# A change to a kernel

A Trainium2 kernel in Tile. Each change is traced through the code before it is run; then its result is given, and at the end why.

## The inputs

From the reference program:

~~~python
D_MODEL = 2048
BATCH = 1
SEQ = 1024
DEPTH = 1
ATTN_HEAD_DIM = 64
ATTN_WIDTH = D_MODEL // 2
ATTN_HEADS = ATTN_WIDTH // ATTN_HEAD_DIM
ATTN_KV_HEADS = ATTN_HEADS // 4
ATTN_GROUP = ATTN_HEADS // ATTN_KV_HEADS
ATTN_KV_COLS = ATTN_KV_HEADS * ATTN_HEAD_DIM
WINDOW = 128
BLOCK = 128
HALO = -(-WINDOW // BLOCK)
N_BUCKETS = 32
MAX_DISTANCE = 128
RET_WIDTH = D_MODEL - ATTN_WIDTH
RET_HEADS = 8
RET_VAL_DIM = RET_WIDTH // RET_HEADS
RET_KEY_DIM = RET_VAL_DIM // 2
RET_QK_COLS = RET_HEADS * RET_KEY_DIM
CHUNK = 128
ROPE_BASE = 10000.0
MIX_WIDTH = ATTN_WIDTH + RET_WIDTH
SPLIT_SIZES = (ATTN_WIDTH, ATTN_KV_COLS, ATTN_KV_COLS, ATTN_WIDTH,
               RET_QK_COLS, RET_QK_COLS, RET_WIDTH, RET_WIDTH)
IN_WIDTH = sum(SPLIT_SIZES)
EPS = 1e-6
kernel_name = 'hymba_swa_retention_block'
_drawn_inputs = setup_inputs
def setup_inputs(seed: int = 0) -> dict:
    key = jax.random.key(seed)
    ks = jax.random.split(key, 12)
    f32 = jnp.float32
    x = jax.random.normal(ks[0], (BATCH, SEQ, D_MODEL), f32)
    norm_w = 1.0 + 0.02 * jax.random.normal(ks[1], (DEPTH, D_MODEL), f32)
    w_in = jax.random.normal(ks[2], (DEPTH, D_MODEL, IN_WIDTH), f32) * D_MODEL ** -0.5
    attn_sink = 0.5 * jax.random.normal(ks[3], (DEPTH, ATTN_HEADS), f32)
    rel_bias = 0.1 * jax.random.normal(ks[4], (N_BUCKETS, ATTN_HEADS), f32)
    attn_out_norm_w = 1.0 + 0.02 * jax.random.normal(ks[5], (DEPTH, ATTN_WIDTH), f32)
    scales = jnp.log(2.0 ** (5.0 + jnp.arange(RET_HEADS, dtype=f32)) - 1.0)
    ret_decay_fwd = scales[None] + 0.05 * jax.random.normal(ks[6], (DEPTH, RET_HEADS), f32)
    ret_decay_bwd = scales[None] + 0.05 * jax.random.normal(ks[7], (DEPTH, RET_HEADS), f32)
    ret_gn_w = 1.0 + 0.02 * jax.random.normal(ks[8], (DEPTH, RET_WIDTH), f32)
    w_out = jax.random.normal(ks[9], (DEPTH, MIX_WIDTH, D_MODEL), f32) * MIX_WIDTH ** -0.5
    final_norm_w = 1.0 + 0.02 * jax.random.normal(ks[10], (D_MODEL,), f32)
    return {'x': x, 'norm_w': norm_w, 'w_in': w_in, 'attn_sink': attn_sink,
            'rel_bias': rel_bias, 'attn_out_norm_w': attn_out_norm_w,
            'ret_decay_fwd': ret_decay_fwd, 'ret_decay_bwd': ret_decay_bwd,
            'ret_gn_w': ret_gn_w, 'w_out': w_out, 'final_norm_w': final_norm_w}
def setup_inputs(seed=0):
    import zlib
    import numpy as np
    out = dict(_drawn_inputs(seed))
    spreads = {}
    factors = {'attn_sink': 8.0, 'attn_out_norm_w': 7.398, 'ret_gn_w': 8.0, 'final_norm_w': 2.863}
    for name, (base, spread) in spreads.items():
        noise = np.random.default_rng([zlib.crc32(name.encode()), seed]).standard_normal(out[name].shape)
        drawn = base * np.exp(spread * noise) if base else spread * noise
        out[name] = __import__('jax').numpy.asarray(drawn.astype(out[name].dtype))
    for name, factor in factors.items():
        out[name] = (out[name] * factor).astype(out[name].dtype)
    return out
~~~

## The kernel

This version passes the check below. Parts that the changes do not touch are left out, as marked.

~~~python
from collections import deque
from contextlib import ExitStack
import concourse.bass as bass
import concourse.tile as tile
from concourse import mybir
from concourse._compat import with_exitstack
from concourse.masks import make_identity
F32 = mybir.dt.float32
F32R = mybir.dt.float32r
AF = mybir.ActivationFunctionType
ALU = mybir.AluOpType
PSUM = bass.MemoryType.PSUM
DRAM = bass.MemoryType.DRAM
S, D, E = 1024, 2048, 5632
NK = D // 128
NT = S // 128
EPS = 1e-6
ATT, RET = 0, 1024
NT2 = 6
STD = [("ka", 0), ("va", 0), ("qa", 0), ("qa", 1), ("qa", 2), ("qa", 3)]
FAST = [("qk", 0), ("vr", 0), ("gr", 0), ("qk", 1), ("ga", 0), ("vr", 1), ("gr", 1), ("ga", 1)]
FAST += [("qk", 2), ("vr", 2), ("ga", 2), ("gr", 2), ("qk", 3), ("vr", 3), ("ga", 3), ("gr", 3)]
HALF = [[[0, 1, 2, 3], [8, 9, 10, 11]], [[4, 5, 6, 7], [12, 13, 14, 15]]]
PLACE = {kk: (half, y, j) for half in range(2) for y in range(2) for j, kk in enumerate(HALF[half][y])}
NO = 16
NS, NF = len(STD), len(FAST)
W_STD = 8 * NS
W_ALL = W_STD + 4 * NF
@with_exitstack
def hybrid_block(ctx: ExitStack, tc: tile.TileContext, a: dict, out: bass.AP):
    nc = tc.nc
    ctx.enter_context(tc.manual_schedule(engines={mybir.EngineType.Pool}))
    V, A, G, T, SP = nc.vector, nc.scalar, nc.gpsimd, nc.tensor, nc.sync
    dram = ctx.enter_context(tc.tile_pool(name="dram", bufs=1, space=DRAM))
    gd = dram.tile([2048, S], F32, name="gd")
    md = dram.tile([2048, S], F32, name="md")
    mpd = dram.tile([8, 128, 2, S], F32, name="mpd")
    kd = dram.tile([256, S], F32, name="kd")
    vd = dram.tile([4, 128, 8, 64], F32, name="vd")
    br = dram.tile([16, 512], F32, name="br")
    bd = dram.tile([16, 128, 512], F32, name="bd")
    dd = dram.tile([8, 128, 128], F32, name="dd")
    qdd = dram.tile([4, 128, 2, 128], F32, name="qdd")
    rbd = dram.tile([128, S], F32, name="rbd")
    qsd = dram.tile([8, 2, 128, S], F32, name="qsd")
    cd = dram.tile([28, 128, 512], F32, name="cd")
    xd = dram.tile([16, 128, 512], F32, name="xd")
    yd = dram.tile([NF, 4, 128, 512], F32, name="yd")
    xm = dram.tile([2, 2, 8, 128, 512], F32, name="xm")
    wc = dram.tile([4, 28, 128, 512], F32, name="wc")
    yo = dram.tile([8, 4, 128, 512], F32, name="yo")
    rqk = dram.tile([4, 2, 128, S], F32, name="rqk")
    vrd = dram.tile([4, 128, 8, 256], F32, name="vrd")
    cp = ctx.enter_context(tc.tile_pool(name="const", bufs=1))
    hp = ctx.enter_context(tc.tile_pool(name="h", bufs=1))
    wp = ctx.enter_context(tc.tile_pool(name="w", bufs=1))
    com = ctx.enter_context(tc.tile_pool(name="com", bufs=1))
    ps = ctx.enter_context(tc.tile_pool(name="ps", bufs=1, space=PSUM))
    ph_ctx = ctx.enter_context(ExitStack())
    stp = ph_ctx.enter_context(tc.tile_pool(name="start", bufs=1))
    cnt = [0]
    phase = [stp]
    def nm(p):
        cnt[0] += 1
        return f"{p}{cnt[0]}"
    rows = {}
    def new_row(r, dt=F32R):
        rows[r] = hp.tile([128, 1024], dt, tag=f"h{r}", name=nm(f"h{r}_"), bufs=1)
        return rows[r]
    ident = cp.tile([128, 128], F32, name="ident")
    nw = cp.tile([128, NK], F32, name="nw")
    ew = cp.tile([128, 16], F32, name="ew")
    nsink = cp.tile([128, 16], F32, name="nsink")
    sink = cp.tile([128, 16], F32, name="sink")
    kdec = cp.tile([128, 16], F32, name="kdec")
    cdec = cp.tile([128, 16], F32, name="cdec")
    rcol = cp.tile([128, 8], F32, name="rcol")
    mhalf = cp.tile([128, 8], F32, name="mhalf")
    ones = cp.tile([128, 2], F32, name="ones")
    pend, given, serial = deque(), {}, {}
    def out_of(pool, shape, dt, tag, bufs):
        n = given[tag] = given.get(tag, -1) + 1
        last = max((k for k, x in enumerate(pend) if x[2][0] == tag and x[2][1] <= n - bufs), default=-1)
        for _ in range(last + 1):
            pend.popleft()[1]()
        t = pool.tile(shape, dt, tag=tag, name=nm(tag + "_"), bufs=bufs)
        serial[t.name] = (tag, n)
        return t
    def store(dst, src, t, then=None, delay=7):
        def go():
            SP.dma_start(dst, src)
            if then is not None:
                then()
        pend.append((pt[0] + delay, go, serial[t.name]))
    def store_now(dst, src, then=None):
        A.dma_start(dst, src)
        if then is not None:
            then()
    def held(t, bufs):
        tag, n = serial[t.name]
        return t
    def flush(everything=False):
        while pend and (everything or pend[0][0] <= pt[0]):
            pend.popleft()[1]()
    def t2(dt=F32):
        return out_of(com, [128, 512], dt, "t2", NT2)
    def et_(tag):
        return out_of(com, [128, 512], F32, tag, 3 if tag == "e2" else 2)
    def rt(dt):
        return wp.tile([128, 512], dt, tag="r", name=nm("r"), bufs=8)
    def wpair(i):
        return w_high(), w_low()
    def w_high():
        return wp.tile([128, 512], F32R, tag="wh", name=nm("wh"), bufs=3)
    def w_low():
        return wp.tile([128, 512], F32R, tag="wl", name=nm("wl"), bufs=3)
    def small(k, tag, bufs=1):
        return phase[0].tile([128, k], F32, tag=tag, name=nm(tag), bufs=bufs)
    def psum(tag, bufs):
        return ps.tile([128, 512], F32, tag=tag, name=nm("ps" + tag), bufs=bufs)
    def pS():
        return psum("ST", 3)
    def pT():
        return psum("ST", 3)
    def pO():
        return psum("O", 1)
    def pM():
        return [psum("Ma", 2), psum("Ma", 2), psum("Mb", 2), psum("Mb", 2)]
    def tt(eng, o, x, y, op):
        eng.tensor_tensor(o, x, y, op)
    def stt(eng, o, x, s, y, op0, op1):
        eng.scalar_tensor_tensor(o, x, s, y, op0, op1)
    def split(o_hi, o_lo, x, eng=None):
        A.copy(o_hi, x)
        tt(eng or V, o_lo, x, o_hi.bitcast(F32), ALU.subtract)
    def rsqrt_small(v, k, tag, bufs=1):
        y = small(k, tag + "y", bufs)
        t = small(k, tag + "t", bufs)
        tt(G, y, v, mhalf[:, :k], ALU.pow)
        newton(t, v, y)
        return y, t
    def newton(t, v, y):
        tt(V, t, v, y, ALU.mult)
        tt(V, t, t, y, ALU.mult)
        V.tensor_scalar(t, t, -0.5, 1.5, ALU.mult, ALU.add)
    def col_to_rows(col, dst):
        for h in range(2):
            p = pS()
            for i in range(4):
# ... lines 150 to 157 left out
                )
            A.copy(dst[h], p)
    wraw, wsp = {}, {}
    n_w = [W_STD]
    def w_src(i):
        if i >= W_STD:
            return a["w_half"][i - W_STD]
        u, j = divmod(i, 8)
        return a["w_in"][8 * u + (j + 7) % 8 if u == NS - 1 else i]
    def w_load(i):
        if i < n_w[0] and i not in wraw and i not in wsp:
            if i < W_STD:
                r = et_("e11")
            else:
                r = rt(F32)
            SP.dma_start(r, w_src(i))
            wraw[i] = r
    def w_split(i):
        if i < n_w[0] and i not in wsp:
            hi, lo = wpair(i)
            split(hi, lo, wraw.pop(i), G)
            wsp[i] = (hi, lo)
    jobs, aux, post = deque(), deque(), deque()
    step = [0]
    done = set()
    def pump(queue, n):
        while queue and n > 0:
            g, wait = queue[0]
            if wait is not None:
# ... lines 187 to 214 left out
    def drain(queue, until):
        while until not in done:
            if not queue:
                flush(True)
                if until is None or until in done:
                    return
            g, _ = queue[0]
            try:
                queue[0] = (g, next(g))
            except StopIteration:
                queue.popleft()
    xraw, xrest = {}, {}
    def t4():
        return out_of(stp, [128, 1024], F32, "t4", 5)
    def x_load(k):
        if k < NK:
            xraw[k] = t4()
            if k:
                SP.dma_start(xraw[k], a["xT"][k])
            else:
                for z in range(2):
                    SP.dma_start(xraw[k][:, 512 * z : 512 * z + 512], a["xT"][k][:, 512 * z : 512 * z + 512])
    def hx(k, part, c0, c1):
        if k < 14:
            return rows[2 * k + part][:, c0:c1]
        z = c0 // 512
        return xrest[k, part, z][:, c0 - 512 * z : c1 - 512 * z]
    def x_split(k):
        if k < NK:
            r = xraw.pop(k)
            n = nw[:, k : k + 1]
            if k >= 14:
                for z in range(2):
                    for part in range(2):
                        xrest[k, part, z] = rt(F32R)
            for z in (0, 512) if k == 0 or k >= 14 else (0,):
                z1 = z + 512 if k == 0 or k >= 14 else 1024
                hi, lo, x = hx(k, 0, z, z1), hx(k, 1, z, z1), r[:, z:z1]
                if k:
                    A.activation(hi, x, AF.Copy, scale=n)
                else:
                    V.tensor_scalar(hi, x, n, None, ALU.mult)
                stt(V, lo, x, n, hi.bitcast(F32), ALU.mult, ALU.subtract)
    rb = []
    def setup():
        make_identity(nc, ident)
        SP.dma_start(ew, a["ew"])
        sb = a["attn_sink"]
        SP.dma_start(sink, bass.AP(tensor=sb.tensor, offset=sb.offset, ap=[[0, 128], [1, 16]]))
        G.memset(mhalf, -0.5)
        V.tensor_scalar(nsink, sink, -1.0, None, ALU.mult)
        yield
    def bias_rows():
        oh = t2()
        SP.dma_start(oh[0:33, :], a["onehot"])
        ra = small(16, "ra")
# ... lines 271 to 274 left out
        T.matmul(p[:16, :], ra[0:33, :], oh[0:33, :], start=True, stop=True)
        bt = t2()
        V.tensor_copy(bt[:16, :], p[:16, :])
        store(br, bt[:16, :], bt, lambda: done.add("rows"), 1)
        yield
    def bias_copies(g):
        yield ready("rows")
        for h in range(4 * g, 4 * g + 4):
            r = t2()
            b0 = br[h : h + 1, 0:512]
            SP.dma_start(r, bass.AP(tensor=b0.tensor, offset=b0.offset, ap=[[0, 128], [1, 512]]))
            yield
            yield
            store(bd[h], r, r, (lambda: done.add(("bias", g))) if h % 4 == 3 else None, 9)
            yield
    def sumsq():
        ssq = small(16, "ssq")
        tiles = {}
# ... lines 293 to 310 left out
        for _ in range(7):
            yield
        rb.extend(et_("e12") for _ in range(2))
        col_to_rows(rcol, rb)
        done.add("rb")
        apace[0] = 2.7
        yield
    def decay():
# ... lines 319 to 345 left out
        V.tensor_scalar(lg, dc, 0.0, None, ALU.min)
        tt(V, lg, lg, acc, ALU.subtract)
        yield
        A.activation(cdec, lg[:, :16], AF.Exp, scale=128.0)
# ... lines 350 to 357 left out
        for h in range(8):
            t = t2()
            o = t[:, 0:128]
            V.tensor_scalar(o, ab[:, 0:128], lg[:, h : h + 1], None, ALU.mult)
            stt(V, o, ab[:, 128:256], lg[:, 8 + h : 9 + h], o, ALU.mult, ALU.add)
            A.activation(o, o, AF.Exp)
            V.tensor_scalar(o, o, 0.125, None, ALU.mult)
            store(dd[h], o, t)
            if h % 2:
                yield
        for p in range(4):
            t = t2()
            o = t[:, 0:256]
            A.activation(o[:, 0:128], ab[:, 256:384], AF.Exp, scale=lg[:, 16 + p : 17 + p])
            A.activation(o[:, 128:256], ab[:, 384:512], AF.Exp, scale=lg[:, 20 + p : 21 + p])
            store(qdd[p], o.rearrange("p (d i) -> p d i", d=2), t, (lambda: done.add("decay")) if p == 3 else None)
            if p % 2:
                yield
    def combine():
        loaded = {}
        def load(j):
            loaded[j] = [t4() for _ in range(2)]
            for y in range(2):
                SP.dma_start(loaded[j][y], a["xT"][4 * y + j])
        load(0)
        yield
        load(1)
        yield
        for j in range(4):
            b = []
            for y in range(2):
                k = 4 * y + j
                for z in range(2):
                    b.append(loaded[j][y][:, 512 * z : 512 * z + 512])
                    stt(V, b[-1], b[-1], nw[:, k : k + 1], rb[z], ALU.mult, ALU.mult)
                yield
            b11, b12, b21, b22 = b
            for p, x, y in ((0, b11, 0), (6, b22, 1), (1, b21, 1)):
                store(cd[4 * p + j], x, loaded[j][y])
            def less(p, x, y):
                c = out_of(stp, [128, 512], F32, "crow", 8)
                tt(V, c, x, y, ALU.subtract)
                store(cd[4 * p + j], c, c)
                return c
            c1 = less(3, b12, b11)
            yield
            c2 = less(2, b22, c1)
            yield
            less(4, b22, b12)
            yield
            less(5, b21, c2)
            if j + 2 < 4:
                load(j + 2)
            yield
    def normalise_rest():
        loaded = {}
        for i in range(8 + 2):
            if i < 8:
                loaded[i] = t4()
                SP.dma_start(loaded[i], a["xT"][8 + i])
            yield
            if i >= 2:
                x = loaded.pop(i - 2)
                for z in range(2):
                    y = x[:, 512 * z : 512 * z + 512]
                    stt(V, y, y, nw[:, 6 + i : 7 + i], rb[z], ALU.mult, ALU.mult)
                    store(xd[2 * (i - 2) + z], y, x)
                yield
    def k_post(tiles):
        while "rb" not in done:
            yield
        for b, t in enumerate(tiles):
            et, hf = b // 2, b % 2
            stt(V, t, t, 0.125, rb[hf], ALU.mult, ALU.mult)
            store(kd[128 * et : 128 * et + 128, 512 * hf : 512 * hf + 512], t, t)
            yield
    def q_post(i, tiles):
        for b, t in enumerate(tiles):
            et, hf = b // 2, b % 2
            for part in range(2):
                x = t2(F32R)
                if part == 0:
                    A.copy(x, t)
                    hi = x
                else:
                    tt(V, x, t, hi.bitcast(F32), ALU.subtract)
                last = (lambda: done.add(("qa", i))) if b == 3 and part else None
                store(qsd[2 * i + et, part, :, 512 * hf : 512 * hf + 512], x.bitcast(F32), x, last, 10)
            yield
    acc = [None]
    def attn_job(g):
        att = phase[0]
        def k4(dt):
            return att.tile([128, 1024], dt, tag="k4", name=nm("k4_"), bufs=3)
        kh, kl, vs = k4(F32R), k4(F32R), k4(F32R)
        bias, qj, P, PT, st = {}, {}, {}, {}, {}
        def load_bias(h):
            bias[h] = att.tile([128, 384], F32, tag="bias", name=nm("bias"), bufs=3)
            b0 = bd[4 * g + h : 4 * g + h + 1, 0:1, 127:128]
            SP.dma_start(bias[h], bass.AP(tensor=b0.tensor, offset=b0.offset, ap=[[511, 128], [1, 384]]))
        def q_load(b2):
            pr, n = divmod(2 * b2, 8)
            q = att.tile([128, 2, 256], F32R, tag="qj", name=nm("qj"), bufs=2)
            for part in range(2):
                src = qsd[2 * g + pr, part, :, 128 * n : 128 * n + 256]
                SP.dma_start(q[64 * part : 64 * part + 64].bitcast(F32), src.rearrange("(c d) t -> d c t", c=2))
            qj[b2] = q
        load_bias(0)
        load_bias(1)
        q_load(0)
        for d2 in range(2):
            SP.dma_start(kl[64 * d2 : 64 * d2 + 64, :].bitcast(F32), kd[64 * g : 64 * g + 64, :])
        vs3 = vs.rearrange("p (t d) -> p t d", d=128)
        SP.dma_start(vs3[:, :, 64:128].bitcast(F32), vd[g])
        for _ in range(4):
            yield
        vr3 = vs3[:, :, 64:128].bitcast(F32)
        for hf in range(2):
            sl = slice(512 * hf, 512 * hf + 512)
            A.copy(kh[:, sl], kl[:, sl].bitcast(F32))
        A.copy(vs3[:, :, 0:64], vr3)
        yield
        for hf in range(2):
            sl = slice(512 * hf, 512 * hf + 512)
            tt(V, kl[:, sl], kl[:, sl].bitcast(F32), kh[:, sl].bitcast(F32), ALU.subtract)
        tt(V, vs3[:, :, 64:128], vr3, vs3[:, :, 0:64].bitcast(F32), ALU.subtract)
        def normalise(b):
            n = b % 8
            W = 128 * (min(n + 2, 8) - max(n - 1, 0))
            sums = st.pop(b)[1]
            V.reciprocal(sums, sums)
            x, y = P[2 * b], P[2 * b + 1]
            V.tensor_scalar(x[:, :W], x[:, :W], sums[:, 0:1], None, ALU.mult)
            A.activation(y[:, :W], y[:, :W], AF.Copy, scale=sums[:, 1:2])
        yield
        for t in range(32 + 8):
            if t >= 6 and t % 2 == 0 and (t - 6) // 2 < 16:
                b = (t - 6) // 2
                pr, n = divmod(b, 8)
                m0, m1 = max(n - 1, 0), min(n + 2, 8)
                hi, lo = PT.pop(b)
                o = pO()
                for i in range(m1 - m0):
                    T.matmul(o[:, :256], vs3[:, m0 + i, :], hi[:, i, :, :], start=(i == 0), stop=False)
                    T.matmul(o[:, :256], vs3[:, m0 + i, :], lo[:, i, :, :], start=False, stop=(i == m1 - m0 - 1))
                u = out_of(att, [128, 2, 128], F32, "u", 2)
                A.copy(u.rearrange("p h q -> p (h q)"), o[:, :256])
                last = (lambda: done.add(("attn", g))) if b == 15 else None
                store_now(mpd[2 * g + pr, :, :, 128 * n : 128 * n + 128], u, last)
            if t >= 4 and t - 4 < 32:
                j = t - 4
# ... lines 509 to 516 left out
                if c == 0:
                    PT[b] = tuple(
                        att.tile([128, 3, 2, 128], F32R, tag=w, name=nm(w), bufs=1) for w in ("PTh", "PTl")
                    )
                hi, lo = PT[b]
                p3 = p.rearrange("p (k q) -> p k q", q=128)[:, :nk, :]
                A.copy(hi[:, :nk, c, :], p3)
                tt(V, lo[:, :nk, c, :], p3, hi[:, :nk, c, :].bitcast(F32), ALU.subtract)
            if t < 32:
                b, c = divmod(t, 2)
# ... lines 527 to 537 left out
                x = att.tile([128, 388], F32, tag="P", name=nm("P"), bufs=4)
# ... lines 539 to 546 left out
                )
                if c == 0 and b:
                    normalise(b - 1)
                if t in (4, 16):
                    load_bias(2 if t == 4 else 3)
                if t % 4 == 1 and t + 3 < 32:
                    q_load(t // 4 + 1)
            if t == 32:
                normalise(15)
            yield
    def attn_sum(g):
        for _ in range(5):
            yield
        for kk in (2 * g, 2 * g + 1):
            for hf in range(2):
                sl = slice(512 * hf, 512 * hf + 512)
                x, y = t2(), t2()
                for part, z in ((0, x), (1, y)):
                    SP.dma_start(z, mpd[kk, 64 * part : 64 * part + 64, :, sl].rearrange("d h t -> (d h) t"))
                for _ in range(6):
                    yield
                tt(V, x, x, y, ALU.add)
                last = (lambda: done.add(("sum", g))) if kk % 2 and hf else None
                store(md[128 * kk : 128 * kk + 128, sl], x, x, last, 12)
                if kk:
                    A.activation(y, x, AF.Square)
# ... lines 573 to 576 left out
    def attn_norm():
# ... lines 578 to 587 left out
        for _ in range(5):
            yield
        rA = phase[0].tile([128, 1024], F32, tag="k4", name="rA", bufs=3)
        col_to_rows(y, [rA[:, 0:512], rA[:, 512:1024]])
        SP.dma_start(rbd, rA)
        done.add("attn_norm")
        yield
    def mixed(kk, hf):
        half, y, j = PLACE[kk]
        return xm[half, y, 4 * hf : 4 * hf + 4, :, 128 * j : 128 * j + 128].rearrange("b p t -> p b t")
    fetched = {}
    def ret_job(p):
        rp = phase[0]
        def r4(tag):
            return rp.tile([128, 1024], F32, tag=tag, name=nm(tag), bufs=1)
        def fetch(p, which):
# ... lines 604 to 606 left out
            if which == "rk":
# ... lines 608 to 610 left out
                t["dt"] = rp.tile([128, 2, 128], F32, tag="dt", name=nm("dt"))
                SP.dma_start(t["dt"], dd[2 * p : 2 * p + 2].rearrange("h j i -> j h i"))
                t["qd"] = rp.tile([128, 2, 128], F32, tag="qd", name=nm("qd"))
                SP.dma_start(t["qd"], qdd[p])
            else:
                t["vt"] = rp.tile([128, 8, 256], F32, tag="vt", name=nm("vt"))
# ... lines 617 to 623 left out
        def ahead(which):
            if p < 3 and ("qk", p + 1) in done and (which == "rk" or ("vr", p + 1) in done):
                fetch(p + 1, which)
        kT, SD, ST, QS, O = {}, {}, {}, {}, {}
        kcol = kdec.rearrange("p (d h) -> p h d", d=2)[:, 2 * p : 2 * p + 2, :]
        def k_tr(h):
            q = pT()
            for c in range(4):
                T.transpose(q[:, 128 * c : 128 * c + 128], rk[:, 512 * h + 128 * c : 512 * h + 128 * c + 128], ident)
            kT[h] = r4("kT")
            dst = kT[h].rearrange("p (c a d x) -> p c a d x", c=4, a=2, d=2)
            src = q.rearrange("p (c a x) -> p c a x", c=4, a=2)
            for ah in range(2):
                for d in range(2):
                    A.activation(dst[:, :, ah, d, :], src[:, :, ah, :], AF.Copy, scale=kcol[:, ah, d : d + 1])
        def s_t(ah, h):
# ... lines 640 to 646 left out
            sd = rp.tile([128, 4, 128], F32, tag="sd", name=nm("sd"), bufs=2)
            SD[ah, h] = sd
            return lambda: tt(
                V, sd, q.rearrange("p (c i) -> p c i", c=4), dt[:, ah : ah + 1, :].to_broadcast([128, 4, 128]), ALU.mult
            )
        def vsl(c8, ah):
            return vt[:, c8, 128 * ah : 128 * ah + 128]
        def kv(ah, h):
            q = pS()
            k4 = kT[h].rearrange("p (c a x) -> p c a x", c=4, a=2)
            for c in range(4):
                T.matmul(
                    q[:, 128 * c : 128 * c + 128], k4[:, c, ah, :], vsl(4 * h + c, ah),
                    start=(c == 0), stop=True, skip_group_check=True,
                )
            return lambda: scan(ah, h, q)
        def scan(ah, h, q):
            if h == 0:
# ... lines 665 to 683 left out
        def q_dec(ah, h):
            x = rp.tile([128, 512], F32, tag="qs", name=nm("qs"))
            src = rq[64 * ah : 64 * ah + 64, 512 * h : 512 * h + 512].rearrange("p (c i) -> p c i", c=4)
            for d in range(2):
                tt(G if d else V, x[64 * d : 64 * d + 64, :].rearrange("p (c i) -> p c i", c=4), src,
                   qd[64 * ah : 64 * ah + 64, d : d + 1, :].to_broadcast([64, 4, 128]), ALU.mult)
            QS[ah, h] = x
        def o_mm(ah, h, part):
            if part == 0:
                O[ah, h] = pO()
            o = O[ah, h]
            for c in (0, 1) if part == 0 else (2, 3):
                n = 4 * h + c
                T.matmul(o[:, 128 * c : 128 * c + 128], SD[ah, h][:, c, :], vsl(n, ah),
# ... lines 698 to 700 left out
            if part == 1:
                on = rp.tile([128, 4, 128], F32, tag="on", name=nm("on"), bufs=2)
                A.copy(on.rearrange("p c d -> p (c d)"), o)
                return lambda: spread(ah, h, on)
        def spread(ah, h, on):
            if True:
# ... lines 707 to 717 left out
        def o_fin(ah, h):
            on, mv2, v, y = O[ah, h]
            t = small(4, "bnt", 2)
            newton(t, v, y)
            tt(V, y, y, t, ALU.mult)
            stt(V, t, mv2[:, :, 0], -1.0, y, ALU.mult, ALU.mult)
            O[ah, h] = (on, t, y)
        def o_norm(ah, h):
            on, t, y = O[ah, h]
            for c in range(4):
                A.activation(on[:, c, :], on[:, c, :], AF.Identity, bias=t[:, c : c + 1], scale=y[:, c : c + 1])
            assert ("gr", p) in done
            e0 = RET + 128 * (2 * p + ah)
            so = t2()
            SP.dma_start(so, gd[e0 : e0 + 128, 512 * h : 512 * h + 512])
            O[ah, h] = (on, so)
        def o_tr(ah, h):
            on, so = O.pop((ah, h))
            q = pT()
            for c in range(4):
                T.transpose(q[:, 128 * c : 128 * c + 128], on[:, c, :], ident)
            e0 = RET + 128 * (2 * p + ah)
            last = (lambda: done.add(("ret", p))) if (ah, h) == (1, 1) else None
            def gated():
                kk = 8 + 2 * p + ah
                stt(V, so, so, ew[:, kk : kk + 1], q, ALU.mult, ALU.mult)
                store(mixed(8 + 2 * p + ah, h), so.rearrange("p (b t) -> p b t", b=4), so, last)
            return gated
        now = []
# ... lines 747 to 797 left out
    def spare(n):
        return rows[16 + n // 2][:, 512 * (n % 2) : 512 * (n % 2) + 512]
    def planned(plan):
        t0 = pt[0]
        for at, _, f, args in sorted(((x[0], n, x[1], x[2:]) for n, x in enumerate(plan)), key=lambda x: x[:2]):
            if pt[0] < t0 + at:
                yield lambda: pt[0] >= t0 + at
            f(*args)
        yield
    def attention_rows(i):
        for n in range(4):
            x = gated[i, n] = spare(16 + (4 * i + n) % 6)
            kk, hf = 2 * i + n // 2, n % 2
            SP.dma_start(x, md[128 * kk : 128 * kk + 128, 512 * hf : 512 * hf + 512])
    gated = {}
    def attention_gates(i, tiles):
        plan = []
        def silu(t):
            A.activation(t, t, AF.Silu)
        def keep(kk, hf, x):
            SP.dma_start(mixed(kk, hf), x.rearrange("p (b t) -> p b t", b=4))
            done.add(("mix", kk, hf))
        for n, t in enumerate(tiles):
            kk, hf, x = 2 * i + n // 2, n % 2, gated[i, n]
# ... lines 822 to 828 left out
    def w_row(st, y, z, j):
        return a["w_out"][((2 * st + y) * 2 + z) * 4 + j]
    def w_copies():
        plan = []
        for n in range(48):
            st, k = divmod(n, 12)
            p, j = (0, 1, 6)[k // 4], k % 4
            plan.append((8 * n, SP.dma_start, wc[st, 4 * p + j], w_row(st, p != 0, p == 6, j)))
        yield from planned(plan)
    def w_combine():
        plan = []
        def load(st, j, x, n):
            SP.dma_start(x[n], w_row(st, n // 2, n % 2, j))
        def less(x, n, m):
            tt(G, x[m], x[n], x[m], ALU.subtract)
        def less_to(x, n, m):
            tt(G, x[n], x[n], x[m], ALU.subtract)
        def keep(st, p, j, x):
            SP.dma_start(wc[st, 4 * p + j], x)
# ... lines 848 to 859 left out
        yield from planned(plan)
        done.add("wc")
    def evac(u, b, p, st):
        kind, i = STD[u]
        hf = b % 2
        d = t2()
        if kind == "va":
            for z in range(2):
# ... lines 868 to 873 left out
            for z in range(2):
                store(
                    vd[:, :, 2 * b + z, :].rearrange("g p d -> p g d"),
                    d[:, 256 * z : 256 * z + 256].rearrange("p (g d) -> p g d", g=4), d,
                )
        elif kind == "ka":
            (V.tensor_copy if b % 2 else A.copy)(d, p)
        else:
            tt(V, d, p, rb[hf], ALU.mult)
        st.append(d)
    todo, parts, rgap, rnext = deque(), deque(), [2.4], [0]
    def row_load(key, r, src):
        lo = new_row(r)[:, 512:1024].bitcast(F32)
        SP.dma_start(lo, src)
    def row_high(key, r, src):
        A.copy(rows[r][:, 0:512], rows[r][:, 512:1024].bitcast(F32))
    def row_low(key, r, src):
        hi, lo = rows[r][:, 0:512], rows[r][:, 512:1024]
        tt(V, lo, lo.bitcast(F32), hi.bitcast(F32), ALU.subtract)
        done.add(key)
    def rows_tick():
        if todo and pt[0] >= max(todo[0][0], rnext[0]):
            rnext[0] = max(rnext[0], pt[0] - 1) + rgap[0]
            x = todo.popleft()[1:]
            row_load(*x)
            parts.append((pt[0] + 10, row_high, *x))
        for n in range(2):
            if parts and pt[0] >= parts[0][0]:
                _, f, *x = parts.popleft()
                f(*x)
                if f is row_high:
                    parts.append((pt[0] + 2, row_low, *x))
                    at = sorted(parts, key=lambda y: y[0])
                    parts.clear()
                    parts.extend(at)
    def rows_done(keys):
        for key in keys:
            while key not in done:
                if todo:
                    todo[0] = (0, *todo[0][1:])
                rnext[0] = 0
                if parts:
                    parts[0] = (0, *parts[0][1:])
                rows_tick()
# ... lines 918 to 927 left out
    G.memset(ones, 1.0)
    A.copy(ones[:, 0:1], ones[:, 1:2])
    w_split(0)
    x_split(0)
# ... lines 932 to 940 left out
    def ready(*names):
        return lambda: all(n in done for n in names)
    def attention(g):
        if g == 1:
            pace[0] = 2.45
        yield ready(("qa", g), ("bias", g), "att")
        yield from attn_job(g)
    def after(gen, *names):
        yield ready(*names)
        assert all(n in done for n in names), names
        yield from gen
    for g in range(4):
# ... lines 953 to 956 left out
    def raw_room(q, which):
        if q < top[0]:
            for x in which:
                raws[q, x] = rt(F32)
    def raw_load(q, x):
        if q < NF:
            SP.dma_start(raws[q, x], a["w_fast"][q, x])
        elif q < top[0]:
            o = q - NF
            drain(jobs, ("ret", 1 if o < 8 else 3))
            assert all(("mix", kk, hf) in done for kk in (range(8) if o >= 8 else range(4)) for hf in range(2))
            SP.dma_start(raws[q, x], xm[o // 8, x % 2, 2 * (o % 4) + x // 2])
    def prep_sums(q, part):
        if not 0 <= q < top[0]:
            return
        eng = G
        if part == 0:
            sums[q] = rt(F32)
            tt(eng, raws[q, 0], raws[q, 0], raws[q, 2], ALU.subtract)
            tt(eng, sums[q], raws[q, 3], raws[q, 0], ALU.subtract)
        elif part == 1:
            tt(eng, raws[q, 2], raws[q, 2], raws[q, 3], ALU.add)
        else:
            tt(eng, sums[q], raws[q, 1], sums[q], ALU.subtract)
    def prep(q, p):
        src = {0: 0, 1: 1, 3: 2, 4: 0, 5: 3}.get(p)
        src = sums[q] if src is None else raws[q, src]
        hi, lo = wpair(q)
        split(hi, lo, src, G)
        ready_w[q, p] = (hi, lo)
    def place(q, p, j):
        return (4 * p if q < NF else (16, 20, 0, 4, 8, 24, 12)[p]) + j
    def multiply(q, p, between):
# ... lines 990 to 993 left out
        for j in range(4):
            ws = slice(128 * j, 128 * j + 128)
            r = place(q, p, j)
            hh, hl = rows[r][:, 0:512], rows[r][:, 512:1024]
            T.matmul(bank, wh[:, ws], hh, start=(j == 0 and p in (0, 1, 3)), stop=False, skip_group_check=True)
            T.matmul(bank, wh[:, ws], hl, start=False, stop=False, skip_group_check=True)
            T.matmul(bank, wl[:, ws], hh, start=False, stop=(j == 3), skip_group_check=True)
# ... lines 1001 to 1003 left out
    later, slot = deque(), [0]
    def lag(n, f):
        later.append((slot[0] + n, f))
    def run_later(everything=False):
        for _ in range(len(later)):
            at, f = later.popleft()
            if everything or at <= slot[0]:
                f()
            else:
                later.append((at, f))
    def quarter(b):
        return et_(("e11", "e12", "e2", "e2")[b])
    def partial(q, b):
        if (q, b) not in outs:
            outs[q, b] = quarter(b)
        return outs[q, b]
    def collect(q, p):
        ba, bb, bc = (banks.get((q, c)) for c in "abc")
        def take(b, bank):
            A.copy(partial(q, b), bank)
        def more(b, bank):
            tt(V, outs[q, b], bank, outs[q, b], ALU.add)
            deliver(q, b)
# ... lines 1027 to 1041 left out
    def deliver(q, b):
        t = outs.pop((q, b))
        if b == 2:
            store_now(yd[q, b], t)
        else:
            store(yd[q, b], t, t, None, 12)
    def slot_list(lo, hi):
        r = []
        for q in range(lo, hi + 1):
            for qq, p in ((q, 0), (q, 1), (q - 1, 6), (q, 2), (q - 1, 5), (q, 3), (q, 4)):
                if lo <= qq < hi:
                    r.append((qq, p))
        return r
    slots = slot_list(0, NF)
    LAST = NF - 1
    def gate_post(kind, i, tiles):
        yield
        yield
        for b, t in enumerate(tiles):
            et, hf = b // 2, b % 2
            A.activation(t, t, AF.Silu)
            c = (0 if kind == "ga" else 8) + 2 * i + et
            store_now(gd[128 * c : 128 * c + 128, 512 * hf : 512 * hf + 512], t)
            yield
            yield
        for _ in range(3 if i == 3 else 6):
            yield
        done.add((kind, i))
    def rope_post(i, tiles):
        for hf in range(2):
            sl = slice(512 * hf, 512 * hf + 512)
            cs, sn = t2(), t2()
            SP.dma_start(cs, a["cos"][:, sl])
            SP.dma_start(sn, a["sin"][:, sl])
            for _ in range(5):
                yield
            for et in range(2):
                t, sh = tiles[2 * et + hf], t2()
                V.stream_shuffle(sh, t, [z ^ 1 for z in range(32)])
                tt(G, t, t, cs, ALU.mult)
# ... lines 1082 to 1084 left out
                tt(V, t, t, sh, ALU.add)
                store(rqk[i, et, :, sl], t, t, (lambda: done.add(("qk", i))) if hf and et else None, 4)
                yield
    def value_post(i, tiles):
        yield
        yield
        for b, t in enumerate(tiles):
            et, hf = b // 2, b % 2
            p = pT()
            for c in range(4):
                T.transpose(p[:, 128 * c : 128 * c + 128], t[:, 128 * c : 128 * c + 128], ident)
            o = t2()
            A.copy(o, p)
            store_now(vrd[i, :, 4 * hf : 4 * hf + 4, 128 * et : 128 * et + 128], o.rearrange("p (c e) -> p c e", c=4))
            yield
            yield
        done.add(("vr", i))
    for u, (kind, i) in enumerate(STD):
        if u == 2:
            drain(aux, "rows")
        plain = [pS(), pS(), pT(), pO()] if u in (2, 4) else pM()
        st = []
        last_u = u == NS - 1
        for pos in range(NK):
# ... lines 1109 to 1117 left out
            if last_u and pos == 0:
# ... lines 1119 to 1121 left out
                phase[0] = ph_ctx.enter_context(tc.tile_pool(name="att", bufs=1, reuse_waits="tile"))
                acc[0] = phase[0].tile([128, 1024], F32, tag="acc", name="acc")
                done.add("att")
                for g in range(1, 4):
                    aux.append((bias_copies(g), None))
                for g in range(4):
                    aux.append((after(attn_sum(g), ("attn", g)), None))
                apace[0] = 3.0
            if last_u and pos == 0:
                for r in [*range(20), *range(24, 28), *range(20, 24)]:
                    todo.append((pt[0] + 4 * (r // 2 + 3) + 1, ("c", r), r, cd[r]))
            if last_u and pos == 7:
                raw_room(0, (2, 0, 3, 1))
                for x in (0, 2, 3, 1):
                    raw_load(0, x)
            elif last_u and pos == 13:
                prep_sums(0, 0)
                prep_sums(0, 1)
            elif last_u and pos in (12, 14):
                prep(*slots[pos // 2 - 6])
            wh, wl = wsp[wi]
            first, last = pos == 0, pos == NK - 1
            for b in range(4):
                p = plain[b]
                if kind == "va":
                    for z in range(2):
# ... lines 1148 to 1150 left out
                        po = p[:, 256 * z : 256 * z + 256]
                        T.matmul(po, hh, wh[:, ws], start=first and z == 0, stop=False, skip_group_check=True)
                        T.matmul(po, hh, wl[:, ws], start=False, stop=False, skip_group_check=True)
                        T.matmul(po, hl, wh[:, ws], start=False, stop=last, skip_group_check=True)
                else:
                    et, hf = b // 2, b % 2
                    ws = slice(256 * kk + 128 * et, 256 * kk + 128 * et + 128)
                    hh, hl = hx(k, 0, 512 * hf, 512 * hf + 512), hx(k, 1, 512 * hf, 512 * hf + 512)
                    T.matmul(p, wh[:, ws], hh, start=first, stop=False)
                    T.matmul(p, wh[:, ws], hl, start=False, stop=False)
                    T.matmul(p, wl[:, ws], hh, start=False, stop=last)
                if last:
                    if u >= 1:
                        drain(aux, "rb")
# ... lines 1165 to 1168 left out
        if kind == "ka":
            post.append((k_post(st), None))
        elif kind == "qa":
            post.append((q_post(i, st), None))
    def retention(p):
        yield ready(("qk", p), ("vr", p), "ret")
        if p == 3:
            pace[0] = 1.9
        yield from ret_job(p)
    def prepare(q, p, first):
        if p == 0 and q > first:
            prep_sums(q, 0)
        elif p == 6:
# ... lines 1182 to 1193 left out
        elif p == 3:
            raw_room(q + 1, (1,))
            raw_load(q + 1, 1)
    step[0] = 16 * NS
    side.append((w_copies(), None))
    for n, (q, p) in enumerate(slots):
        slot[0] = n
        prepare(q, p, 0)
        def between():
            if n + 2 < len(slots):
                prep(*slots[n + 2])
            run_later()
        if not q:
            rows_done([("c", r) for r in range(4 * p, 4 * p + 4)])
        multiply(q, p, between)
        collect(q, p)
        if q == LAST and p < 4:
            for r in range(4 * p, 4 * p + 4):
                todo.append((pt[0] + 2, ("x", r), r, xd[r]))
        if (q, p) == (LAST, 4):
            n_w[0] = W_ALL
            w_load(W_STD)
            w_load(W_STD + 1)
        elif (q, p) == (LAST, 6):
            w_split(W_STD)
    run_later(True)
    def o_rows(at, st, p):
        for j in range(4):
            todo.append((at, ("row", st, p, j), place(NF, p, j), wc[st, 4 * p + j]))
    oslots = slot_list(NF, NF + NO)
    dest, wanted, squares, outp, ys = {}, {}, {}, [None], {}
    for n, (q, p) in enumerate(oslots):
        b = {0: 0, 2: 1, 3: 3, 5: 2}.get(p)
        if b is not None:
            wanted.setdefault(max(n - 3, -1), []).append((q - NF, b))
    def open_output():
        drain(jobs, ("ret", 3))
        flush(True)
        ph_ctx.close()
        outp[0] = phase[0] = ph_ctx.enter_context(tc.tile_pool(name="outp", bufs=1, reuse_waits="tile"))
        ys["fw"] = phase[0].tile([128, D], F32, tag="fw", name="fw")
        s_ = a["final_norm_w"]
        SP.dma_start(ys["fw"], bass.AP(tensor=s_.tensor, offset=s_.offset, ap=[[0, 128], [1, D]]))
        ys["junk"] = pO()
        for blk in range(8):
            ys[blk] = phase[0].tile([128, 1024], F32, tag="y", name=nm("y"), bufs=8)
            squares[blk] = small(4, "sq", 8)
        apace[0] = 1.0
    def o_request(o, b):
        st, blk, f = o // 4, 2 * (o % 4) + b // 2, b % 2
        if st >= 2 and outp[0] is None:
            open_output()
        if st == 2:
            t = ys[blk][:, 512 * f : 512 * f + 512]
        else:
            t = t2() if st == 3 and b < 2 else quarter(b)
        dest[o, b] = t
        if st < 2:
            c0 = 1024 * st + 512 * f
            SP.dma_start(t, a["x"][128 * blk : 128 * blk + 128, c0 : c0 + 512])
        else:
            SP.dma_start(t, yo[4 * (st - 2) + o % 4, b])
    def o_collect(q, p):
        o = q - NF
        b, bank = {0: (0, "a"), 1: (0, "b"), 2: (1, "a"), 3: (3, "c"), 4: (3, "a"), 5: (2, "a"), 6: (1, "c")}[p]
        t = dest[o, b]
        tt(V, t, banks[q, bank], t, ALU.add)
        if p in (1, 4, 5, 6):
            o_deliver(o, b)
    def o_deliver(o, b):
        st, blk, f = o // 4, 2 * (o % 4) + b // 2, b % 2
        t = dest[o, b]
        if st < 2:
            store(yo[4 * st + o % 4, b], t, t, None, 6)
            return
        def square():
            z = 2 * (st - 2) + f
            A.activation(ys["junk"], t, AF.Square, accum_out=squares[blk][:, z : z + 1])
            if st == 3 and b in (1, 2):
                aux.append((finish(blk, (dest[o, b - b % 2], dest[o, b - b % 2 + 1])), None))
        lag(1, square)
    def finish(blk, ts):
        v, y, t = (small(1, x, 2) for x in ("fv", "fy", "ft"))
        V.tensor_reduce(v, squares[blk], mybir.AxisListType.X, ALU.add)
        V.tensor_scalar(v, v, 1.0 / D, EPS, ALU.mult, ALU.add)
        tt(G, y, v, mhalf[:, :1], ALU.pow)
        yield
        yield
        newton(t, v, y)
        tt(V, y, y, t, ALU.mult)
        for c in range(4):
            z = ys[blk][:, 512 * c : 512 * c + 512] if c < 2 else ts[c - 2]
            stt(V, z, z, y, ys["fw"][:, 512 * c : 512 * c + 512], ALU.mult, ALU.mult)
            yield
            dst = out[128 * blk : 128 * blk + 128, 512 * c : 512 * c + 512]
            if c < 2:
                SP.dma_start(dst, z)
            else:
                store(dst, z, z, None, 1)
            yield
    def o_ready(n):
        pass
    def first_slots(w, b):
        if (w, b) == (1, 0):
            top[0] = NF + NO
            raw_room(NF, (2, 0, 3, 1))
            for x in (0, 2, 3, 1):
                raw_load(NF, x)
        elif (w, b) == (3, 0):
            for x in wanted.pop(-1):
                o_request(*x)
# ... lines 1305 to 1310 left out
    for u, (kind, i) in enumerate(FAST):
        if u == 4:
# ... lines 1313 to 1317 left out
            phase[0] = ph_ctx.enter_context(tc.tile_pool(name="ret", bufs=1, reuse_waits="tile"))
            done.add("ret")
            pace[0], apace[0] = 3.0, 2.2
            for g in range(4):
# ... lines 1322 to 1337 left out
        tiles = []
        for w in range(4):
# ... lines 1340 to 1345 left out
            for b in range(4):
                et, hf = b // 2, b % 2
                p = whole[b]
                if kind == "ga" and (w, b) == (2, 0):
                    attention_rows(i)
                if w == 1 + b // 2:
                    tiles.append(quarter(b))
                    SP.dma_start(tiles[b], yd[u, b])
                for kk in range(2):
                    ws = slice(256 * kk + 128 * et, 256 * kk + 128 * et + 128)
                    row = 2 * (2 * w + kk) + hf
                    hh, hl = rows[row][:, 0:512], rows[row][:, 512:1024]
                    last = (w, kk) == (3, 1)
                    T.matmul(p, wh[:, ws], hh, start=(w, kk) == (0, 0), stop=False)
                    T.matmul(p, wh[:, ws], hl, start=False, stop=False)
                    T.matmul(p, wl[:, ws], hh, start=False, stop=last)
                    if last:
                        tt(V, tiles[b], p, tiles[b], ALU.add)
                    point()
# ... lines 1365 to 1377 left out
    for n, (q, p) in enumerate(oslots):
        slot[0] = n
        o = q - NF
        st = o // 4
# ... lines 1382 to 1384 left out
        def between():
            if n + 2 < len(oslots):
                o_ready(n + 2)
                prep(*oslots[n + 2])
            run_later()
        rows_done([("row", st, p, j) for j in range(4)])
        multiply(q, p, between)
        o_collect(q, p)
        if o % 4 == 3 and st < 3:
            rgap[0] = 2.0
            o_rows(pt[0] + 2, st + 1, p)
# ... lines 1396 to 1428 left out
def _layout(i):
# ... lines 1430 to 1432 left out
    wo = np.asarray(i["w_out"])[0]
    qa, ka, va, ga, qr, kr, vr, gr = 0, 1024, 1280, 1536, 2560, 3072, 3584, 4608
    def columns(kind, n):
        if kind == "qk":
            return np.concatenate([w[:, qr + 128 * n : qr + 128 * n + 128], w[:, kr + 128 * n : kr + 128 * n + 128]], axis=1)
        c0 = {"qa": qa, "ka": ka, "va": va, "ga": ga, "vr": vr, "gr": gr}[kind] + 256 * n
        c = w[:, c0 : c0 + 256]
        return c[:, paired(256)] if kind == "ga" else c
    def paired(n):
        return np.arange(n).reshape(-1, 2, 64).transpose(0, 2, 1).reshape(-1)
# ... lines 1443 to 1471 left out
def kernel(**inputs):
# ... lines 1473 to 1477 left out
    for name, v in _layout(inputs).items():
        v = np.ascontiguousarray(v)
        arrays["in_" + name] = v
        args[name] = nc.dram_tensor("in_" + name, v.shape, mybir.dt.from_np(v.dtype), kind="ExternalInput").ap()
    out = nc.dram_tensor("out_0", (S, D), F32, kind="ExternalOutput").ap()
# ... lines 1483 to 1487 left out
~~~

## The check

Each version is built for the chip and then run in the instruction-level simulator with its race detector on. The run must end, and the outputs must be finite and agree with the reference within bounds. A version can fail by a data race, a semaphore race, a deadlock, NaN or inf, wrong values, a read of memory that it has not written, or a refusal by the build. The simulator fills memory that was never written with NaN and refuses most reads of bytes that still belong to an earlier tile. Tile gives a tile its slot at its first write; tiles of one tag take their slots in the order in which the code first writes them, while other ready work may be reordered; a deadlock over slots is found when the kernel is built.

## Change 1, to the kernel above

~~~diff
--- before.py
+++ after.py
@@ -29,7 +29,7 @@
 @with_exitstack
 def hybrid_block(ctx: ExitStack, tc: tile.TileContext, a: dict, out: bass.AP):
     nc = tc.nc
-    ctx.enter_context(tc.manual_schedule(engines={mybir.EngineType.Pool}))
+    ctx.enter_context(tc.manual_schedule(engines={mybir.EngineType.Pool,mybir.EngineType.Activation,mybir.EngineType.DVE,mybir.EngineType.SP,mybir.EngineType.PE}))
     V, A, G, T, SP = nc.vector, nc.scalar, nc.gpsimd, nc.tensor, nc.sync
     dram = ctx.enter_context(tc.tile_pool(name="dram", bufs=1, space=DRAM))
     gd = dram.tile([2048, S], F32, name="gd")
@@ -434,16 +434,16 @@
     def q_post(i, tiles):
         for b, t in enumerate(tiles):
             et, hf = b // 2, b % 2
-            for part in range(2):
-                x = t2(F32R)
-                if part == 0:
-                    A.copy(x, t)
-                    hi = x
-                else:
-                    tt(V, x, t, hi.bitcast(F32), ALU.subtract)
-                last = (lambda: done.add(("qa", i))) if b == 3 and part else None
-                store(qsd[2 * i + et, part, :, 512 * hf : 512 * hf + 512], x.bitcast(F32), x, last, 10)
-            yield
+            hi = t2(F32R)
+            A.copy(hi, t)
+            store(qsd[2 * i + et, 0, :, 512 * hf : 512 * hf + 512], hi.bitcast(F32), hi, None, 10)
+            for _ in range(3):
+                yield
+            tt(V, t.bitcast(F32R), t, hi.bitcast(F32), ALU.subtract)
+            last = (lambda: done.add(("qa", i))) if b == 3 else None
+            store(qsd[2 * i + et, 1, :, 512 * hf : 512 * hf + 512], t, t, last, 10)
+            for _ in range(3):
+                yield
     acc = [None]
     def attn_job(g):
         att = phase[0]
~~~

### Trace

1. The hunks.
 - Hunk 1 widens `manual_schedule` from Pool to Pool, Activation, DVE, SP and PE. It touches every queue and every tag whose slots are reused.
 - Hunk 2 rewrites `q_post`. One `t2` tile `hi` per quarter replaces two. The low part goes in place into `t` through `t.bitcast(F32R)`. Three yields follow each half, so the generator has 24 yields instead of 4. Tag `t2` (6 slots), `qsd` parts 0 and 1, and flag `("qa", i)` are involved.

2. Names and operands of hunk 2. The tiles in `st` come from `d = t2()` in `evac`, so `serial[t.name]` exists and `store(..., t, t, last, 10)` finds it. Both inputs of the subtraction are [128,512] four-byte SBUF tiles starting at partition 0, so there is no quadrant mismatch. The output covers exactly the bytes of input `t`. The Trainium skill's VectorE page warns of partial overlap in the two-port modes; `tensor_tensor` has none of those, and this overlap is exact.

3. Values. Previously `x` was an F32R tile holding `t - hi`, stored as F32 bits. Now the F32R view of `t` receives the same difference and `t` is stored as F32. The `qsd` indices `[2*i+et, 0]` and `[2*i+et, 1]` match the former `part`. `q_load` reads both parts unchanged. The numbers agree.

4. Could `t` be overwritten before `hi` has read it? `A.copy(hi, t)` reads `t`, and the subtraction needs `hi`, so it waits for that copy. The store of `t` comes after the subtraction in the program and reads the tile it wrote. Ordered.

5. Is `("qa", i)` set too early? `last` rides on the low store of b == 3. `pend` is a FIFO: `flush` and `out_of` pop from the left, so the high store of b == 3 and all earlier ones have been issued when the flag is set. The attention loads are written only after `ready(("qa", g), ...)`, and DRAM tile tracking gives them their data waits. Closed.

6. Slots of `t2`, by hand, with no other user. The tiles t0..t3 have serials n..n+3.
 - b=0: hi0 = n+4. b=1: hi1 = n+5. Six are live.
 - b=2: hi2 = n+6. `out_of` finds the last pending entry of the tag with serial at most n, which is t0's store, and pops everything up to it; hi0's store has gone before it. Both slots come free from instructions already written.
 - b=3: hi3 = n+7 pops up to t1's store.
 - Next `evac`: n+8 pops t2's store and n+9 pops t3's, unless `flush` has already issued them, if the generator is finished.
 Every release lies before the new tile's first write in program order. In-order queues can therefore make progress.

7. Does interleaving break this? In unit 5, `q_post(2)` can run beside `bias_copies(1..3)`, which also takes `t2`. Take t0..t3 = n..n+3, hi0 n+4, a bias row n+5, hi1 n+6, a row n+7, hi2 n+8, hi3 n+9. At hi3 the pop covers serials up to n+3. t2's store has been pushed by then, and hi2's entry stands before it, so both go. Left live are t3, at most a bias row or two, and hi3: under six. A strict ring would require t3 itself to be free here, but slots come from a free pool. The earlier `q_post` supports that: its lo2 at n+9 would likewise have needed t3.

8. Should the next `evac` arrive before 24 yields have passed? `pump` is left out, so the rate is not shown. Assume 16 yields per unit: hi0..hi2 are n+4..n+6 and t2 has been subtracted. The evac takes n+7..n+10, and its pops reach t2's store. Live are t3 and four new tiles, then hi3 makes six. Still no shortage.

9. Hunk 1: can in-order queues deadlock? They can if a tile's first write is written before the last accessor of a tile whose slot it needs. Checks on printed code follow.
 - `PTh`/`PTl`, bufs 1: `PT[b]` is first written at t = 4+2b. `PT.pop(b-1)` and its matmuls occur at t = 6+2(b-1) = 4+2b, earlier in the loop body.
 - `qj`, bufs 2: `q_load(2)` at t=5; `qj[0]` serves t=0..3, though its reading lines are partly left out.
 - `bias`, bufs 3: head 3 is loaded at t=16, after heads 0 and 1 end with pr=0.
 - `t4`, bufs 5: `load(j+2)` follows every `less` of j, and `out_of` issues the older stores.
 - `h{r}`, bufs 1: `("x", r)` loads are queued after `multiply(LAST, p)`, and `rows_done` forces the load, copy and subtraction before the reading matmuls.

10. PSUM: in units 2 and 4, `plain = [pS(), pS(), pT(), pO()]` holds all three `ST` slots and `O` for a whole unit. With PE in order, an aux matmul into `ST` written mid-unit would wait on later matmuls. `drain(aux, "rows")` at u == 2 completes `bias_rows`, `drain(aux, "rb")` at the end of unit 1 completes `col_to_rows(rcol, rb)`, and attention waits for `"att"`, set in unit 5 where `pM()` is used. Whether `decay` uses PSUM is not printed.

11. Tag `e12`, bufs 2: `rb` holds both slots until `evac` of unit 5 reads `rb[hf]`. The first `quarter(1)` comes in the `slots` loop after that. `combine` and `normalise_rest` use the `start` pool's tags, and the pool in `phase` changes at unit 5; the closing lines there are left out.

12. SP order: could a delayed store stand behind a load that needs its slot? `out_of` pops the necessary stores before returning the tile, so they precede its load on SP. Direct `store_now` calls sit on Activation after their producing copy. Tags `r`, `wh` and `wl` bypass `out_of`, but their consumers are G, A, V and T instructions, and `prep` runs two slots ahead with three pairs: at `between` of slot n, pair n+2 takes the slot of n-1, whose matmuls are written. The refill of `r` lies partly in unseen `prepare`.

13. Races: a fixed order does not remove dependency tracking; Tile still emits the semaphores. No bank sharing or alias is added.

14. Weighing. The riskiest new access is the in-place write of `t`, held across yields while `t2` slots turn over. It is closed by `pend.popleft()[1]()` in `out_of`, with the store registered under `t`'s own serial. The remaining risk is a slot cycle on the newly ordered queues in unprinted lines (`pump`, `prepare`, `ret_job`'s plan). The printed lines all put releases before reuse. The forecast is a pass, with deadlock as the main alternative.

Verdict before the run: it passes the check (chance of passing: 75 in 100).

### Result

The version deadlocked.

~~~text
DeadlockException: Deadlock detected!
Tile e2_2869_14737 (needed by I-14738, InstDMACopy from kernel.py::1255) is waiting for a slot of tag 'e2' of pool 'com' (bufs=3); all of that tag's slots are held by e2_2827_14483, e2_2855_14644, e2_2859_14666.
If the tiles on a line above must be live at the same time, raise bufs= for their tag or give some of them another tag.
  line 1483, in kernel: with tile.TileContext(nc) as tc:
~~~

## Trying a fix

Counted from the printed line numbers, kernel.py::1255 is the `yo` load in `o_request`. With `st == 3`, outputs b = 2 and 3 share tag `e2`, three slots. The last output is o = 15. Counting slots from its p = 0, `wanted` requests o = 14's b = 3 at -5 and b = 2 at 1, and o = 15's b = 3 at 2 and b = 2 at 5. So the message's holders are likely the first three. Output 14's b = 2 is delivered at 4; `lag(1, square)` appends `finish` only at 5, and that needs further steps before its stores. `out_of` has no store to pop. Adding SP to `manual_schedule` puts those later stores behind the waiting load. A repair must supply a fourth slot; `e11` stands idle after `st < 2`, costing no space.

~~~diff
--- before.py
+++ after.py
@@ -1247,5 +1247,5 @@
             t = ys[blk][:, 512 * f : 512 * f + 512]
         else:
-            t = t2() if st == 3 and b < 2 else quarter(b)
+            t = t2() if st == 3 and b < 2 else quarter(0 if (st, b) == (3, 2) else b)
         dest[o, b] = t
         if st < 2:
~~~

Output 15's b = 2 tile now needs only the `e11` slot of output 13, whose stores must already be written, since the message shows output 15's b = 3 holding a slot. The b = 3 tiles keep all three slots of `e2`. Shape, dtype and pool match, so the space total is unchanged, and `serial` carries the new tag to `finish`. Few allocations remain after slot 5. The risk is a hidden cycle or race in the left-out closing lines. Chance of passing: 84 in 100.

The patched version passed the check.

The run confirms the cause and that `e11` had room; the patched version was not run on a chip. The patch cures the fault: all four stage 3 tiles with b = 2 move to `e11`, and all five queues stay in manual order. "A repair must supply a fourth slot" is too strong: writing the freeing stores before the request would also do. That `e11` is idle rests partly on left-out lines, and so do the place in the loop where `o_request` is called for a slot and the pace at which `finish` is stepped. `q_post` was not tested alone.

## Why change 1 failed

With SP in `manual_schedule`, SP issues in written order, so a load that waits for a slot blocks every SP store written after it. The store that frees the slot therefore has to be written before the load. This follows from the changed line and the code of `finish`, and the message and the run of the patch agree with it. Before the change, SP lay outside manual order, and the scheduler could issue a later ready store first.

On a chip. The build stops while the instructions are being ordered, so no program exists and nothing reaches a chip.

The trace in hindsight. Step 12 went wrong: "`out_of` pops the necessary stores before returning the tile, so they precede its load on SP." `out_of` searches only `pend`. A store that `finish` has not yet pushed is not there, and `default=-1` lets the request through. The same step's "Direct `store_now` calls sit on Activation after their producing copy" is also too broad: in `gate_post` the last write before `store_now` is a Silu activation, not a copy. That slip did not cause the deadlock.

Step 9 sampled tags but left out `e2`, and step 11 took only `quarter(1)`; no step visited `o_request`, `finish` or the end of `oslots`. Running the printed `slot_list` shows the difference. Output 14's b = 2 tile is requested at (15, 1), four slots after (13, 5), whereas output 15's is requested at (15, 3), one slot after (14, 5), because the tail has no next q.

Step 14's "The printed lines all put releases before reuse" is false for the same reason. Its "The remaining risk is a slot cycle on the newly ordered queues in unprinted lines" pointed the wrong way, since `o_request`, `o_deliver` and `finish` are printed. It did name deadlock as the main alternative. The patched version passed with `q_post` as changed, which agrees with the accounting in steps 2 to 6.

To carry over. When a change fixes the order of a queue carrying both loads and deferred stores, run each slot-limited tag through the last trips of its loop, and check that a store on that queue which frees the slot is written before the load that needs it, not merely due from a lagged generator.
